# Decode mLSTM state update: outer product moved from masked matmuls to a row spread plus a ScalarE scale

A Trainium2 kernel in raw Bass, reviewed for correctness before it was run.

## The reference

~~~python
import jax, jax.numpy as jnp
from jax import lax
import numpy as np
D_MODEL = 1024
BATCH = 1
SEQ = 2048
DEPTH = 2
DEC_BATCH = 8
DEC_SEQ = 1
PAST_LEN = 8192
PAGE_SIZE = 128
MIX_WIDTH = D_MODEL
A_HEADS = 8
A_HEAD_DIM = MIX_WIDTH // 2 // A_HEADS
A_WIDTH = A_HEADS * A_HEAD_DIM
Q_BLOCK = 128
B_GROUPS = 8
B_WIDTH = MIX_WIDTH - A_WIDTH
B_GROUP_DIM = B_WIDTH // B_GROUPS
B_CHUNK = 128
C_HEADS = 4
C_WIDTH = MIX_WIDTH
C_HEAD_DIM = C_WIDTH // C_HEADS
C_CHUNK = 128
CONV_W = 4
N_ATTN_LAYERS = (DEPTH + 1) // 2
N_MLSTM_LAYERS = DEPTH // 2
EVEN_COLS = 4 * A_WIDTH + A_HEADS + 3 * B_WIDTH
ODD_COLS = 3 * C_WIDTH + 2 * C_HEADS
EPS = 1e-6
kernel_name = "fox_gmlp_mlstm_hybrid_step"
F32 = jnp.float32
def _split(x, sizes):
    out, o = [], 0
    for s in sizes:
        out.append(x[..., o:o + s])
        o += s
    return out
def rmsnorm(x, g):
    xf = x.astype(F32)
    return (xf * lax.rsqrt(jnp.mean(xf * xf, -1, keepdims=True) + EPS) * g).astype(x.dtype)
def fox_block(q, k, v, cq, ck, qpos, kpos):
    s = jnp.einsum('bqhd,bkhd->bhqk', q, k).astype(F32) * (q.shape[-1] ** -0.5)
    s = s + cq.swapaxes(1, 2)[:, :, :, None] - ck.swapaxes(1, 2)[:, :, None, :]
    s = jnp.where(kpos[None, :] <= qpos[:, None], s, -jnp.inf)
    p = jax.nn.softmax(s, axis=-1)
    return jnp.einsum('bhqk,bkhd->bqhd', p.astype(v.dtype), v)
def fox_prompt(q, k, v, logf):
    B, S, H, Dh = q.shape
    c = jnp.cumsum(logf, axis=1)
    nb = S // Q_BLOCK
    kpos = jnp.arange(S)
    qb = q.reshape(B, nb, Q_BLOCK, H, Dh).swapaxes(0, 1)
    cb = c.reshape(B, nb, Q_BLOCK, H).swapaxes(0, 1)
    def one_block(args):
        i, qi, ci = args
        return fox_block(qi, k, v, ci, c, i * Q_BLOCK + jnp.arange(Q_BLOCK), kpos)
    out = lax.map(one_block, (jnp.arange(nb), qb, cb))
    return out.swapaxes(0, 1).reshape(B, S, H, Dh)
def fox_sample(q, k, v, logf, kc, vc, lfc, page_table):
    DB, T, H, Dh = q.shape
    past = page_table.shape[1] * kc.shape[1]
    k_all = jnp.concatenate([kc[page_table].reshape(DB, past, H, Dh).astype(k.dtype), k], 1)
    v_all = jnp.concatenate([vc[page_table].reshape(DB, past, H, Dh).astype(v.dtype), v], 1)
    lf_all = jnp.concatenate([lfc[page_table].reshape(DB, past, H).astype(F32), logf], 1)
    c = jnp.cumsum(lf_all, axis=1)
    return fox_block(q, k_all, v_all, c[:, past:], c, past + jnp.arange(T), jnp.arange(past + T))
def gmlp_mix(v, w_s, b_s):
    B, L, _ = v.shape
    n = -(-L // B_CHUNK)
    vp = jnp.pad(v, ((0, 0), (0, n * B_CHUNK - L), (0, 0)))
    vc = vp.reshape(B, n, B_CHUNK, B_GROUPS, B_GROUP_DIM)
    w = jnp.tril(w_s)
    y = jnp.einsum('gts,bnsgc->bntgc', w, vc) + b_s.T[None, None, :, :, None]
    return y.reshape(B, n * B_CHUNK, B_WIDTH)[:, :L]
def even_mixer(h, g, w_in, b_f, ln_g, ln_b, w_s, b_s, w_out, past):
    B, L, _ = h.shape
    xn = rmsnorm(h, g)
    q, k, v, fg, za, u, vb, zb = _split(xn @ w_in, (A_WIDTH, A_WIDTH, A_WIDTH, A_HEADS, A_WIDTH, B_WIDTH, B_WIDTH, B_WIDTH))
    q = q.reshape(B, L, A_HEADS, A_HEAD_DIM)
    k = k.reshape(B, L, A_HEADS, A_HEAD_DIM)
    v = v.reshape(B, L, A_HEADS, A_HEAD_DIM)
    logf = jax.nn.log_sigmoid(fg.astype(F32) + b_f)
    if past is None:
        att = fox_prompt(q, k, v, logf)
    else:
        att = fox_sample(q, k, v, logf, *past)
    ya = att.reshape(B, L, A_WIDTH) * jax.nn.silu(za)
    u = jax.nn.gelu(u, approximate=False)
    vf = jax.nn.gelu(vb, approximate=False).astype(F32)
    mu = jnp.mean(vf, -1, keepdims=True)
    var = jnp.mean((vf - mu) ** 2, -1, keepdims=True)
    vn = ((vf - mu) * lax.rsqrt(var + EPS) * ln_g + ln_b).astype(h.dtype)
    yb = u * gmlp_mix(vn, w_s, b_s) * jax.nn.silu(zb)
    y = jnp.concatenate([ya, yb], -1) @ w_out
    return (h + y).astype(h.dtype), (k, v, logf, vn)
def causal_conv(x, buf, w, b):
    L = x.shape[1]
    xp = jnp.concatenate([buf.astype(x.dtype), x], 1)
    y = b + sum(xp[:, j:j + L] * w[j] for j in range(CONV_W))
    return y, xp[:, xp.shape[1] - (CONV_W - 1):]
def mlstm_chunkwise(q, k, v, log_i, log_f, C0, n0, m0):
    B, L, H, D = q.shape
    Lc = C_CHUNK if L % C_CHUNK == 0 else L
    nc = L // Lc
    def to_chunks(a):
        return a.reshape(B, nc, Lc, *a.shape[2:]).swapaxes(0, 1)
    xs = tuple(map(to_chunks, (q.astype(F32) * (D ** -0.5), k.astype(F32), v.astype(F32), log_i, log_f)))
    causal = jnp.tril(jnp.ones((Lc, Lc), bool))
    def step(carry, inp):
        C, n, m = carry
        qc, kc, vc, ic, fc = inp
        bT = jnp.cumsum(fc, axis=1).swapaxes(1, 2)
        iT = ic.swapaxes(1, 2)
        Dm = jnp.where(causal, bT[:, :, :, None] - bT[:, :, None, :] + iT[:, :, None, :], -jnp.inf)
        prior = bT + m[:, :, None]
        mt = jnp.maximum(prior, jnp.max(Dm, -1))
        W = jnp.exp(Dm - mt[..., None])
        a = jnp.exp(prior - mt)
        Sm = W * jnp.einsum('bthd,bshd->bhts', qc, kc)
        num = jnp.einsum('bhts,bshd->bthd', Sm, vc) + a.swapaxes(1, 2)[..., None] * jnp.einsum('bthk,bhkv->bthv', qc, C)
        den = jnp.sum(Sm, -1) + a * jnp.einsum('bthk,bhk->bht', qc, n)
        den = jnp.maximum(jnp.abs(den), jnp.exp(-mt))
        hc = num / den.swapaxes(1, 2)[..., None]
        m_new = mt[:, :, -1]
        wl = jnp.exp(bT[:, :, -1:] - bT + iT - m_new[..., None])
        a_l = jnp.exp(prior[:, :, -1] - m_new)
        C_new = a_l[..., None, None] * C + jnp.einsum('bhs,bshk,bshv->bhkv', wl, kc, vc)
        n_new = a_l[..., None] * n + jnp.einsum('bhs,bshk->bhk', wl, kc)
        return (C_new, n_new, m_new), hc
    (C, n, m), hs = lax.scan(step, (C0.astype(F32), n0.astype(F32), m0.astype(F32)), xs)
    return hs.swapaxes(0, 1).reshape(B, L, H, D), C, n, m
def mlstm_mixer(h, g, w_in, b_i, b_f, cw, cb, wq, wk, wv, ng, skip, w_out, C0, n0, m0, buf):
    B, L, _ = h.shape
    xn = rmsnorm(h, g)
    xc, z, o, ig, fg = _split(xn @ w_in, (C_WIDTH, C_WIDTH, C_WIDTH, C_HEADS, C_HEADS))
    xconv, new_buf = causal_conv(xc, buf, cw, cb)
    xconv = jax.nn.silu(xconv)
    xh = xconv.reshape(B, L, C_HEADS, C_HEAD_DIM)
    q = jnp.einsum('blhd,hde->blhe', xh, wq)
    k = jnp.einsum('blhd,hde->blhe', xh, wk)
    v = jnp.einsum('blhd,hde->blhe', xc.reshape(B, L, C_HEADS, C_HEAD_DIM), wv)
    log_i = ig.astype(F32) + b_i
    log_f = jax.nn.log_sigmoid(fg.astype(F32) + b_f)
    hc, C, n, m = mlstm_chunkwise(q, k, v, log_i, log_f, C0, n0, m0)
    mu = jnp.mean(hc, -1, keepdims=True)
    var = jnp.mean((hc - mu) ** 2, -1, keepdims=True)
    hn = ((hc - mu) * lax.rsqrt(var + EPS)).reshape(B, L, C_WIDTH) * ng
    y = (jax.nn.sigmoid(o) * hn + skip * xconv) * jax.nn.silu(z)
    return (h + y @ w_out).astype(h.dtype), (C, n, m, new_buf)
def setup_inputs(seed: int = 0) -> dict:
    key = jax.random.key(seed)
    keys = iter(jax.random.split(key, 48))
    def rnd(shape, scale=1.0, shift=0.0):
        return jax.random.normal(next(keys), shape, F32) * scale + shift
    n_pages = PAST_LEN // PAGE_SIZE
    n_used = DEC_BATCH * n_pages
    n_phys = n_used + max(1, n_used // 4)
    perm = jax.random.permutation(next(keys), n_phys)
    page_table = perm[:n_used].reshape(DEC_BATCH, n_pages).astype(jnp.int32)
    LA, LC = N_ATTN_LAYERS, N_MLSTM_LAYERS
    return {
        "x_prompt": rnd((BATCH, SEQ, D_MODEL)),
        "x_sample": rnd((DEC_BATCH, DEC_SEQ, D_MODEL)),
        "cache_k": rnd((LA, n_phys, PAGE_SIZE, A_HEADS, A_HEAD_DIM)),
        "cache_v": rnd((LA, n_phys, PAGE_SIZE, A_HEADS, A_HEAD_DIM)),
        "cache_logf": jax.nn.log_sigmoid(rnd((LA, n_phys, PAGE_SIZE, A_HEADS), 1.0, 3.0)),
        "state_c": rnd((LC, DEC_BATCH, C_HEADS, C_HEAD_DIM, C_HEAD_DIM), 0.1),
        "state_n": rnd((LC, DEC_BATCH, C_HEADS, C_HEAD_DIM), 0.1),
        "state_m": rnd((LC, DEC_BATCH, C_HEADS), 0.5),
        "state_conv": rnd((LC, DEC_BATCH, CONV_W - 1, C_WIDTH)),
        "page_table": page_table,
        "norm_g": rnd((DEPTH, D_MODEL), 0.02, 1.0),
        "final_g": rnd((D_MODEL,), 0.02, 1.0),
        "even_w_in": rnd((LA, D_MODEL, EVEN_COLS), D_MODEL ** -0.5),
        "even_b_f": rnd((LA, A_HEADS), 0.5, 3.0),
        "gmlp_ln_g": rnd((LA, B_WIDTH), 0.02, 1.0),
        "gmlp_ln_b": rnd((LA, B_WIDTH), 0.02),
        "gmlp_w_s": rnd((LA, B_GROUPS, B_CHUNK, B_CHUNK), B_CHUNK ** -0.5),
        "gmlp_b_s": rnd((LA, B_GROUPS, B_CHUNK), 0.02, 1.0),
        "even_w_out": rnd((LA, MIX_WIDTH, D_MODEL), MIX_WIDTH ** -0.5),
        "odd_w_in": rnd((LC, D_MODEL, ODD_COLS), D_MODEL ** -0.5),
        "odd_b_i": rnd((LC, C_HEADS), 0.1),
        "odd_b_f": jnp.linspace(3.0, 6.0, C_HEADS, dtype=F32)[None, :] + rnd((LC, C_HEADS), 0.1),
        "conv_w": rnd((LC, CONV_W, C_WIDTH), CONV_W ** -0.5),
        "conv_b": rnd((LC, C_WIDTH), 0.02),
        "mlstm_w_q": rnd((LC, C_HEADS, C_HEAD_DIM, C_HEAD_DIM), C_HEAD_DIM ** -0.5),
        "mlstm_w_k": rnd((LC, C_HEADS, C_HEAD_DIM, C_HEAD_DIM), C_HEAD_DIM ** -0.5),
        "mlstm_w_v": rnd((LC, C_HEADS, C_HEAD_DIM, C_HEAD_DIM), C_HEAD_DIM ** -0.5),
        "mlstm_norm_g": rnd((LC, C_WIDTH), 0.02, 1.0),
        "mlstm_skip": rnd((LC, C_WIDTH), 0.02, 1.0),
        "odd_w_out": rnd((LC, C_WIDTH, D_MODEL), C_WIDTH ** -0.5),
    }
def reference(x_prompt, x_sample, cache_k, cache_v, cache_logf, state_c, state_n, state_m, state_conv, page_table,
              norm_g, final_g, even_w_in, even_b_f, gmlp_ln_g, gmlp_ln_b, gmlp_w_s, gmlp_b_s, even_w_out,
              odd_w_in, odd_b_i, odd_b_f, conv_w, conv_b, mlstm_w_q, mlstm_w_k, mlstm_w_v, mlstm_norm_g,
              mlstm_skip, odd_w_out):
    hp, hs = x_prompt, x_sample
    kp, vp, lp, ks, vs, ls, chv = [], [], [], [], [], [], []
    cp, np_, mp, bp, cs, ns, ms, bs = [], [], [], [], [], [], [], []
    for l in range(DEPTH):
        j = l // 2
        if l % 2 == 0:
            ew = (norm_g[l], even_w_in[j], even_b_f[j], gmlp_ln_g[j], gmlp_ln_b[j], gmlp_w_s[j], gmlp_b_s[j], even_w_out[j])
            hp, (k1, v1, lf1, _) = even_mixer(hp, *ew, past=None)
            hs, (k2, v2, lf2, vb2) = even_mixer(hs, *ew, past=(cache_k[j], cache_v[j], cache_logf[j], page_table))
            kp.append(k1); vp.append(v1); lp.append(lf1)
            ks.append(k2); vs.append(v2); ls.append(lf2); chv.append(vb2)
        else:
            ow = (norm_g[l], odd_w_in[j], odd_b_i[j], odd_b_f[j], conv_w[j], conv_b[j], mlstm_w_q[j], mlstm_w_k[j],
                  mlstm_w_v[j], mlstm_norm_g[j], mlstm_skip[j], odd_w_out[j])
            B = hp.shape[0]
            C0 = jnp.zeros((B, C_HEADS, C_HEAD_DIM, C_HEAD_DIM), F32)
            n0 = jnp.zeros((B, C_HEADS, C_HEAD_DIM), F32)
            m0 = jnp.zeros((B, C_HEADS), F32)
            buf0 = jnp.zeros((B, CONV_W - 1, C_WIDTH), hp.dtype)
            hp, (c1, n1, m1, b1) = mlstm_mixer(hp, *ow, C0, n0, m0, buf0)
            hs, (c2, n2, m2, b2) = mlstm_mixer(hs, *ow, state_c[j], state_n[j], state_m[j], state_conv[j])
            cp.append(c1); np_.append(n1); mp.append(m1); bp.append(b1)
            cs.append(c2); ns.append(n2); ms.append(m2); bs.append(b2)
    y_prompt = rmsnorm(hp, final_g)
    y_sample = rmsnorm(hs, final_g)
    return (y_prompt, y_sample,
            jnp.stack(kp), jnp.stack(vp), jnp.stack(lp),
            jnp.stack(ks), jnp.stack(vs), jnp.stack(ls), jnp.stack(chv),
            jnp.stack(cp), jnp.stack(np_), jnp.stack(mp), jnp.stack(bp),
            jnp.stack(cs), jnp.stack(ns), jnp.stack(ms), jnp.stack(bs))
_drawn_inputs = setup_inputs
def setup_inputs(seed=0):
    import zlib
    import numpy as np
    out = dict(_drawn_inputs(seed))
    spreads = {}
    factors = {'cache_logf': 3.339,
     'final_g': 7.994,
     'gmlp_ln_g': 10.692,
     'gmlp_ln_b': 9.316,
     'gmlp_b_s': 7.104,
     'mlstm_norm_g': 42.682,
     'mlstm_skip': 35.59}
    for name, (base, spread) in spreads.items():
        noise = np.random.default_rng([zlib.crc32(name.encode()), seed]).standard_normal(out[name].shape)
        drawn = base * np.exp(spread * noise) if base else spread * noise
        out[name] = __import__('jax').numpy.asarray(drawn.astype(out[name].dtype))
    for name, factor in factors.items():
        out[name] = (out[name] * factor).astype(out[name].dtype)
    return out
~~~

## The kernel before

This version passed the check below.

Parts that the change does not touch are left out, as marked.

~~~python
import concourse.bass as bass
from concourse import mybir
from contextlib import ExitStack
F32 = mybir.dt.float32
BF16 = mybir.dt.bfloat16
I32 = mybir.dt.int32
ALU = mybir.AluOpType
ACT = mybir.ActivationFunctionType
AX = mybir.AxisListType
P = 128
D = 1024
KC = D // P
SEQ = 2048
NT = SEQ // P
NB = 8
PAGES = 64
N_PHYS = 640
AH, AD = 8, 64
AW = AH * AD
BW = 512
BG = 8
CH, CD = 4, 256
CW = CH * CD
EVEN_COLS = 4 * AW + AH + 3 * BW
ODD_COLS = 3 * CW + 2 * CH
EPS = 1e-6
NEG = -1e30
COL = {"q": 0, "k": AW, "v": 2 * AW, "fg": 3 * AW, "za": 3 * AW + AH, "u": 4 * AW + AH,
       "vb": 4 * AW + AH + BW, "zb": 4 * AW + AH + 2 * BW}
LEAD = 2
# ... lines 31 to 42 left out
class Scope:
# ... lines 44 to 51 left out
    def sb(self, name, shape, dt=F32):
        return self.stack.enter_context(self.nc.sbuf_tensor(f"{self.tag}_{name}", shape, dt))
    def ps(self, name, shape=(P, 512), dt=F32):
        return self.stack.enter_context(self.nc.psum_tensor(f"{self.tag}_{name}", list(shape), dt))
    def sem(self, name):
        self.taken.append(self.nc.alloc_semaphore(name=f"{self.tag}_{name}"))
# ... lines 58 to 60 left out
def even_project(nc, io, keep):
    with ExitStack() as stack:
# ... lines 63 to 87 left out
        TR = [s.ps(f"TR{i}") for i in range(2)]
        PJ = [s.ps(f"PJ{i}") for i in range(4)]
        MX = s.ps("MX")
        SM = s.ps("SM")
        BANK = {"vb": PJ[0], "u": PJ[1], "zb": PJ[2], "za": PJ[3], "q": PJ[0], "k": PJ[1], "v": PJ[2]}
        SBANK = {"vb": PJ[0], "u": PJ[1], "zb": PJ[2], "za": PJ[3], "q": TR[0], "k": TR[1], "v": MX}
        w_s_in = xT[1]
        with ExitStack() as st2:
# ... lines 96 to 122 left out
            def _(pool):
                nc.gpsimd.memset(keep["ident"][:], 0.0).then_inc(const, 1)
                nc.gpsimd.memset(keep["ones"][:], 1.0).then_inc(const, 1)
                nc.gpsimd.memset(keep["minus_half"][:], -0.5).then_inc(const, 1)
# ... lines 127 to 132 left out
                nc.gpsimd.affine_select(out=keep["ident"][:], in_=keep["ident"][:], compare_op=ALU.not_equal,
                                        fill=1.0, base=0, pattern=[[-1, P]], channel_multiplier=1).then_inc(const, 1)
                nc.gpsimd.affine_select(out=keep["ident_bf"][:], in_=keep["ident_bf"][:], compare_op=ALU.not_equal,
                                        fill=1.0, base=0, pattern=[[-1, P]], channel_multiplier=1).then_inc(const, 1)
                nc.gpsimd.affine_select(out=keep["upto"][:], in_=keep["ones"][:], compare_op=ALU.is_ge,
                                        fill=0.0, base=0, pattern=[[1, P]], channel_multiplier=-1).then_inc(const, 1)
                nc.gpsimd.affine_select(out=keep["after"][:], in_=keep["ones"][:], compare_op=ALU.is_gt,
                                        fill=0.0, base=0, pattern=[[-1, P]], channel_multiplier=1).then_inc(const, 1)
                nc.gpsimd.affine_select(out=keep["mask_bf"][:], in_=keep["mask_bf"][:], compare_op=ALU.is_ge,
                                        fill=NEG, base=0, pattern=[[-1, P]], channel_multiplier=1).then_inc(const, 1)
                nc.gpsimd.affine_select(out=keep["maskT_bf"][:], in_=keep["maskT_bf"][:], compare_op=ALU.is_ge,
                                        fill=-NEG, base=0, pattern=[[1, P]], channel_multiplier=-1).then_inc(const, 1)
                pool.wait_ge(loads["ws"], 16)
                nc.gpsimd.affine_select(out=w_s_in[:], in_=w_s_in[:], compare_op=ALU.is_ge, fill=0.0, base=0,
                                        pattern=[[0, BG], [-1, P]], channel_multiplier=1).then_inc(step.sem, 1)
                step.wait(pool, "meansq")
                nc.gpsimd.tensor_scalar(msq[0:NB, :], ssq[0:NB, :], 1.0 / D, EPS, ALU.mult, ALU.add).then_inc(step.sem, 1)
# ... lines 150 to 236 left out
        with ExitStack() as st2:
# ... lines 238 to 247 left out
            GROUPS = 16
            USES = GROUPS // 4
# ... lines 250 to 298 left out
            def _(act):
# ... lines 300 to 315 left out
                def body(t, pair, r, last):
# ... lines 317 to 326 left out
                    wait_stage(act, st["p_zb"], t)
                    nc.scalar.activation(thb[:], BANK["zb"][:], ACT.Tanh, scale=0.5).then_inc(st["a_zb"], 1)
                    wait_stage(act, st["p_za"], t)
                    wait_stage(act, st["gza"], t, back=1)
                    nc.scalar.activation(tha[:], BANK["za"][:], ACT.Tanh, scale=0.5).then_inc(st["a_za"], 1)
                    for n, buf, scale in (("q", q_sb, AD ** -0.5), ("k", k_sb, 1.0), ("v", v_sb, 1.0)):
                        wait_stage(act, st[f"p_{n}"], t)
                        wait_dma(act, out[n], t, back=1)
                        nc.scalar.activation(buf[:], BANK[n][:], ACT.Copy, scale=scale).then_inc(st[f"a_{n}"], 1)
                        wait_stage(act, st[f"a_{n}"], t)
                        act.dma_start(io[f"{n}_prompt"][bass.ds(t * P, P), :], buf[:]).then_inc(out[n], 16)
# ... lines 338 to 459 left out
def decode_softmax(nc, io, keep):
    HG = AH * PAGES
    with ExitStack() as st:
# ... lines 463 to 477 left out
        B = [s.ps(f"B{i}") for i in range(8)]
# ... lines 479 to 490 left out
        def _(sp):
            with nc.allow_non_contiguous_dma(reason="512 page numbers"):
                sp.dma_start(idx[:], io["page_table"].rearrange("b g -> (b g)").rearrange("(i p) -> p i", p=P)).then_inc(loads["idx"], 16)
            for k in range(KC):
                sp.dma_start(keep["w_out"][:, k, :], io["even_w_out"][k * P:(k + 1) * P, :]).then_inc(keep["w_out_in"], 16)
            sp.wait_ge(step.sem, step.names.index("logf") + 1)
            with nc.allow_non_contiguous_dma(reason="gates are eight wide"):
                sp.dma_start(io["logf_prompt"].rearrange("(t p) h -> p t h", p=P), plf[:]).then_inc(outs, 16)
                sp.dma_start(io["logf_sample"], slf[:]).then_inc(outs, 16)
            sp.wait_ge(step.sem, step.names.index("self") + 1)
            sp.dma_start(io["self_row"], keep["s_self"][:]).then_inc(stored, 16)
            sp.wait_ge(stored, 16)
# ... lines 503 to 524 left out
        def _(act):
# ... lines 526 to 528 left out
            nc.scalar.activation(pz[:], pz[:], ACT.Exp, scale=-1.0)
            nc.scalar.activation(sz[:], sz[:], ACT.Exp, scale=-1.0).then_inc(step.sem, 1)
            step.wait(act, "ln")
            nc.scalar.activation(pz[:], pz[:], ACT.Ln, bias=1.0)
# ... lines 533 to 539 left out
            step.wait(act, "negc")
            nc.scalar.activation(keep["negc"][:].rearrange("p t h -> p h t"), B[0][:, 0:P].rearrange("p (h t) -> p h t", t=NT), ACT.Copy, scale=-1.0).then_inc(step.sem, 1)
            step.wait(act, "exps")
            nc.scalar.activation(flat, flat, ACT.Exp).then_inc(step.sem, 1)
        @block.vector
        def _(dve):
# ... lines 546 to 572 left out
            step.wait(dve, "diag")
            nc.vector.tensor_scalar(diag[:], keep["ident"][0:NB * AH, 0:NB * AH], mx1[:], None, ALU.mult).then_inc(step.sem, 1)
            step.wait(dve, "minus")
            nc.vector.tensor_tensor(flat, flat, B[2][:, 0:NB * AH].unsqueeze(2).to_broadcast([P, NB * AH, PAGES + 1]), ALU.subtract).then_inc(step.sem, 1)
# ... lines 577 to 583 left out
        def _(pe):
# ... lines 585 to 596 left out
            nc.tensor.matmul(B[0][:, 0:P], keep["upto"][:], plf_h[:].rearrange("p h t -> p (h t)"), start=True, stop=False)
            nc.tensor.matmul(B[0][:, 0:P], keep["ones"][:], pincl[:], start=False, stop=True).then_inc(step.sem, 1)
            step.wait(pe, "turn_max")
            nc.tensor.transpose(B[1][0:NB * AH, 0:P], mx[:], keep["ident"][:]).then_inc(step.sem, 1)
            step.wait(pe, "spread")
            nc.tensor.matmul(B[2][:, 0:NB * AH], keep["ones"][0:NB * AH, :], diag[:], start=True, stop=True).then_inc(step.sem, 1)
            step.wait(pe, "spread_sums")
            nc.tensor.matmul(B[3][:, 0:NB * AH], keep["ones"][:], mx[:], start=True, stop=True).then_inc(step.sem, 1)
def attend(nc, io, keep):
    with ExitStack() as st:
        s = Scope(nc, st, "at")
        w_out, w_in = keep["w_out"], keep["w_out_in"]
        KT = s.sb("KT", [AD + 1, AH, SEQ])
        V = s.sb("V", [P, NT, AW])
        QT = s.sb("QT", [AD + 1, AH, P])
# ... lines 612 to 627 left out
        S = s.ps("S", (P, SEQ))
        T = [s.ps(f"T{i}") for i in range(2)]
        O = s.ps("O")
        Y = s.ps("Y")
# ... lines 632 to 650 left out
        C = 2
# ... lines 652 to 657 left out
        HALVED = 8
        HALF = 1024
# ... lines 660 to 786 left out
        def _(dve):
# ... lines 788 to 790 left out
            def maximum(t, h, r):
                dve.wait_ge(exped, before(t, h - 1))
                for k, (lo, hi, _) in enumerate(parts(t, r)):
                    dve.wait_ge(scored, before(t, h) + (k + 1))
                    if t < HALVED:
                        nc.vector.tensor_reduce(nmax[r][:], S[:, lo:hi], AX.X, ALU.max, negate=True).then_inc(maxed, 1)
                    else:
                        nc.vector.tensor_reduce(part[r][:, k:k + 1], S[:, lo:hi], AX.X, ALU.max, negate=True).then_inc(parted, 1)
                if t >= HALVED:
                    dve.wait_ge(parted, h * 2 + ((t - HALVED) * 2 * AH + 2))
# ... lines 801 to 974 left out
        with ExitStack() as st2:
# ... lines 976 to 983 left out
            def _(sp):
                sp.dma_start(rows, io["s_mixed"]).then_inc(load, 16)
                sp.dma_start(xs, io["x_sample"]).then_inc(load, 16)
                sp.dma_start(vs, io["v_sample"].rearrange("b (h d) -> b h d", h=AH)).then_inc(load, 16)
                sp.wait_ge(step.sem, len(step.names))
                sp.dma_start(io["h1_sample"], xs).then_inc(stored, 16)
# ... lines 990 to 995 left out
            def _(dve):
                nc.vector.tensor_copy(attT, keep["s_dec"][:, 0:4 * NB].rearrange("p (b c) -> p c b", c=4)).then_inc(step.sem, 1)
                dve.wait_ge(load, 48)
                step.wait(dve, "self_v")
                nc.vector.tensor_tensor(v3(own), vs, keep["s_self"][:].unsqueeze(2).to_broadcast([NB, AH, AD]), ALU.mult).then_inc(step.sem, 1)
                step.wait(dve, "add_v")
                nc.vector.tensor_tensor(own, own, T[0][0:NB, :], ALU.add).then_inc(step.sem, 1)
# ... lines 1003 to 1021 left out
def mlstm(nc, io, keep):
    with ExitStack() as st:
# ... lines 1024 to 1032 left out
        B = [bank_scope.ps(f"B{i}") for i in range(8)]
        w_final_in = s.sem("w_final_in")
        GATES = 3 * CW
        A1 = CD + 1
        with ExitStack() as st2:
# ... lines 1038 to 1060 left out
            M = s2.sb("M", [CH, P])
# ... lines 1062 to 1073 left out
            INTER, INTRA = (5, 0, 7, 1), (6, 2, 3, 4)
            UPD = INTER + INTRA
# ... lines 1076 to 1112 left out
            def _(pool):
# ... lines 1114 to 1122 left out
                nc.gpsimd.affine_select(out=sel[:], in_=sel[:], compare_op=ALU.not_equal, fill=1.0, base=0,
                                        pattern=[[-1, CH], [0, P]], channel_multiplier=1).then_inc(const, 1)
                pool.wait_ge(loads, 16 * 10)
                nc.gpsimd.tensor_tensor(ngh[:], ngh[:], keep["half"][:].to_broadcast([P, D]), ALU.mult).then_inc(const, 1)
# ... lines 1127 to 1140 left out
            def _(act):
                act.dma_start(g_row[:], io["norm_g"][1, :].partition_broadcast(P)).then_inc(loads, 16)
                act.dma_start(ngh[:], io["norm_c"].partition_broadcast(P)).then_inc(loads, 16)
                act.dma_start(skiph[:], io["skip"].partition_broadcast(P)).then_inc(loads, 16)
                act.dma_start(b_if[:, 0:CH], io["odd_b_i"].partition_broadcast(P)).then_inc(loads, 16)
                act.dma_start(b_if[:, CH:2 * CH], io["odd_b_f"].partition_broadcast(P)).then_inc(loads, 16)
# ... lines 1147 to 1164 left out
                def body(t, first=False, last=False):
# ... lines 1166 to 1185 left out
                    wait_stage(act, q["d_cv2"], t)
                    nc.scalar.activation(th[:], cv[:], ACT.Tanh, scale=0.5).then_inc(q["a_th"], 1)
                    wait_stage(act, q["p_o"], t)
                    wait_stage(act, q["d_A"], t, back=1)
# ... lines 1190 to 1195 left out
                    wait_stage(act, q["a_abs"], t)
                    nc.scalar.activation(e4[:], e4[:], ACT.Exp, scale=-1.0).then_inc(q["a_e"], 1)
                    wait_stage(act, q["a_e"], t)
                    nc.scalar.activation(e4[:], e4[:], ACT.Ln, bias=1.0).then_inc(q["a_ln"], 1)
# ... lines 1200 to 1231 left out
                    for h in range(CH):
                        wait_stage(act, q["p_inter"], t, per_tile=4, nth=h + 1)
                        wait_stage(act, q["d_num"], t, back=1, per_tile=4)
                        nc.scalar.activation(inter[:, h, :], B[INTER[h]][:, 0:A1], ACT.Identity, scale=dd[:, h:h + 1]).then_inc(q["a_inter"], 1)
                tiles(act, body)
            @block.vector
# ... lines 1238 to 1341 left out
            def _(pe):
# ... lines 1343 to 1352 left out
                def body(t, first=False, last=False):
# ... lines 1354 to 1377 left out
                    for banks, wt_, stage in (((4, 5), wq, "p_q"), ((6, 7), wk, "p_k")):
                        if stage == "p_k":
                            wait_stage(pe, q["d_lf"], t)
                            nc.tensor.matmul(B[2][:, 8:12], keep["upto"][:], lf[:], start=True, stop=True)
                            nc.tensor.matmul(B[2][:, 12:16], keep["ones"][:], lf[:], start=True, stop=True)
                            nc.tensor.matmul(B[2][0:CH, 16:17], lf[:], keep["ones"][:, 0:1], start=True, stop=True).then_inc(q["p_cum"], 1)
                            wait_stage(pe, q["d_sz"], t)
                        for n in range(8):
# ... lines 1386 to 1395 left out
                    wait_stage(pe, q["d_gg"], t)
                    nc.tensor.transpose(B[2][0:CH, 32:32 + P], gg[:], keep["ident"][:]).then_inc(q["p_gT"], 1)
                    wait_stage(pe, q["a_q"], t)
                    for h in range(CH):
# ... lines 1400 to 1407 left out
                    for h in range(CH):
                        nc.tensor.matmul(B[3][:, h * P:(h + 1) * P], sel[:, h, :], M[:], start=True, stop=True)
                        nc.tensor.matmul(B[3][:, h * P:(h + 1) * P], keep["ident_bf"][:], keep["maskT_bf"][:], start=False, stop=True, skip_group_check=True)
                    nc.tensor.transpose(B[2][:, 20:24], M[:], keep["ident"][0:CH, 0:CH]).then_inc(q["p_M"], 1)
                    wait_stage(pe, q["d_skip"], t)
                    for h in range(CH):
# ... lines 1414 to 1429 left out
                    for h in range(CH):
                        nc.tensor.matmul(B[INTRA[h]][:, 0:A1], smT[:, h, :], va[:, h, :], start=True, stop=True).then_inc(q["p_intra"], 1)
                    for n in range(8):
                        h, c = n // 2, n % 2
                        if n < 4:
                            wait_stage(pe, q["a_inter"], t, per_tile=4, nth=n + 1)
                        else:
                            wait_stage(pe, q["d_num"], t, per_tile=4, nth=n - 3)
                        nc.tensor.matmul(B[UPD[n]][:, 0:A1], kw[:, h * CD + c * P:h * CD + (c + 1) * P], va[:, h, :], start=True, stop=True).then_inc(q["p_c"], 1)
                tiles(pe, body)
        with ExitStack() as st2:
# ... lines 1441 to 1443 left out
            tap = s2.sb("tap", [NB, 4, D])
            xT, cT, xcT = (s2.sb(n, [P, KC, NB]) for n in ("xT", "cT", "xcT"))
            qTm = s2.sb("qTm", [P, KC, NB, NB])
            eye = s2.sb("eye", [P, NB, NB])
            SLOTS = 6
            C = ([s2.sb(f"C{i}", [P, 2, CD])[:] for i in range(SLOTS // 2)]
                 + [w[:, i, D:D + 2 * CD].rearrange("p (c v) -> p c v", c=2) for i in range(SLOTS // 2)])
            ad = s2.sb("ad", [NB, NB, CH])
            a_bc = s2.sb("a_bc", [P, NB * CH])
            ssq, msq, rstd = (s2.sb(n, [NB, 1]) for n in ("ssq", "msq", "rstd"))
            g8 = s2.sb("g8", [NB, 8])
            e4, lf, m4, pr, mt, qk, qn, smw, den, dinv, var4, rs4 = (s2.sb(n, [NB, CH]) for n in (
                "e4", "lf", "m4", "pr", "mt", "qk", "qn", "smw", "den", "dinv", "var4", "rs4"))
            dd = s2.sb("dd", [NB, 12])
            st6, mv = s2.sb("st6", [NB, CH, 6]), s2.sb("mv", [NB, CH, 2])
            xload, load, nload, stored, eyed = (s2.sem(n) for n in ("xload", "load", "nload", "stored", "eyed"))
            c_in = [s2.sem(f"c_in{i}") for i in range(SLOTS)]
            c_out = [s2.sem(f"c_out{i}") for i in range(SLOTS)]
            masked, crossed, updated = s2.sem("masked"), s2.sem("crossed"), s2.sem("updated")
            step = Chain(s2.sem("step"), (
                "square msq rstd xn turn xT project gates sz g8 abs exp ln lf prior mt dd edd "
                "taps add0 add1 add2 add3 cth cs turn_c cT qkv qkv_out qk1 qk2 qn2 smw aqn den absd dmax dinv "
                "wk an nn turn_q qTm ad spread a_bc loop n1 n2 n3 hc st mv var rs hn A B skip E y").split())
            n = xs
            kw, tmp, th = tap[:, 1, :], tap[:, 2, :], tap[:, 3, :]
            km = [tap[:, 0, :], tap[:, 3, :]]
            h4 = lambda ap: ap.rearrange("p (h v) -> p h v", h=CH)
            wide = lambda ap: ap.unsqueeze(2).to_broadcast([NB, CH, CD])
            block = st2.enter_context(nc.Block())
            PAIRS = [(b, h) for b in range(NB) for h in range(CH)]
            @block.sync
            def _(sp):
                sp.dma_start(xs[:], io["h1_sample"]).then_inc(xload, 16)
                sp.dma_start(buf[:], io["state_conv"]).then_inc(load, 16)
                sp.dma_start(m4[:], io["state_m"]).then_inc(load, 16)
                sp.dma_start(acc[:], io["conv_b"].partition_broadcast(NB)).then_inc(load, 16)
                for j in range(4):
                    sp.dma_start(tap[:, j, :], io["conv_w"][j, :].partition_broadcast(NB)).then_inc(load, 16)
                state = io["state_c"].rearrange("(n c p) v -> n p c v", c=2, p=P)
                new = io["c_sample"].rearrange("(n c p) v -> n p c v", c=2, p=P)
                for i in range(SLOTS // 2):
                    sp.dma_start(C[i], state[i]).then_inc(c_in[i], 16)
                sp.wait_ge(step.sem, step.names.index("turn") + 1)
                sp.dma_start(n[:], io["state_n"]).then_inc(nload, 16)
                sp.wait_ge(step.sem, step.names.index("project") + 1)
                for i in range(SLOTS // 2, SLOTS):
                    sp.dma_start(C[i], state[i]).then_inc(c_in[i], 16)
                for k in range(KC):
                    sp.dma_start(w[:, k, 0:D], io["odd_w_out"][k * P:(k + 1) * P, :]).then_inc(w_final_in, 16)
                sp.wait_ge(step.sem, step.names.index("mt") + 1)
                sp.dma_start(io["m_sample"], mt[:]).then_inc(stored, 16)
                sp.wait_ge(step.sem, step.names.index("gates") + 1)
                sp.dma_start(io["conv_sample"][:, 0:2, :], buf[:, 1:3, :]).then_inc(stored, 16)
                sp.dma_start(io["conv_sample"][:, 2, :], xc[:]).then_inc(stored, 16)
                sp.wait_ge(step.sem, step.names.index("nn") + 1)
                sp.dma_start(io["n_sample"], n[:]).then_inc(stored, 16)
                for i in range(len(PAIRS)):
                    sp.wait_ge(updated, i + 1)
                    sp.dma_start(new[i], C[i % SLOTS]).then_inc(c_out[i % SLOTS], 16)
                    old = i - SLOTS // 2
                    if old >= 0 and old + SLOTS < len(PAIRS):
                        sp.wait_ge(c_out[old % SLOTS], 16 * (old // SLOTS + 1))
                        sp.dma_start(C[old % SLOTS], state[old + SLOTS]).then_inc(c_in[old % SLOTS], 16)
                for i in range(SLOTS):
                    sp.wait_ge(c_out[i], 16 * len(PAIRS[i::SLOTS]))
                sp.wait_ge(step.sem, len(step.names))
                sp.dma_start(io["y2_sample"], sz[:]).then_inc(stored, 16)
                sp.wait_ge(stored, 16 * 5)
            @block.gpsimd
            def _(pool):
                nc.gpsimd.memset(eye[:], 0.0).then_inc(eyed, 1)
                pool.wait_ge(eyed, 1)
                nc.gpsimd.affine_select(out=eye[:], in_=eye[:], compare_op=ALU.not_equal, fill=1.0, base=0,
                                        pattern=[[1, NB], [-1, NB]], channel_multiplier=0).then_inc(eyed, 1)
                step.wait(pool, "rstd")
                nc.gpsimd.tensor_tensor(rstd[:], msq[:], keep["minus_half"][0:NB, :], ALU.pow).then_inc(step.sem, 1)
                step.wait(pool, "rs")
                nc.gpsimd.tensor_tensor(rs4[:], var4[:], keep["minus_half"][0:NB, :].to_broadcast([NB, CH]), ALU.pow).then_inc(step.sem, 1)
            @block.scalar
            def _(act):
                act.wait_ge(xload, 16)
                nc.scalar.activation(qs[:], xs[:], ACT.Square, accum_out=ssq[:]).then_inc(step.sem, 1)
                step.wait(act, "xT")
                nc.scalar.activation(xT[:], B[0][:, 0:KC * NB].rearrange("p (k b) -> p k b", b=NB), ACT.Copy).then_inc(step.sem, 1)
                step.wait(act, "gates")
                for m in range(2):
                    nc.scalar.activation(xc[:, 512 * m:512 * m + 512], B[1 + m][0:NB, :], ACT.Copy)
                    nc.scalar.activation(sz[:, 512 * m:512 * m + 512], B[3 + m][0:NB, :], ACT.Tanh, scale=0.5)
                    op = nc.scalar.activation(tho[:, 512 * m:512 * m + 512], B[5 + m][0:NB, :], ACT.Tanh, scale=0.5)
                op.then_inc(step.sem, 1)
                step.wait(act, "abs")
                nc.scalar.activation(e4[:], g8[:, CH:2 * CH], ACT.Abs).then_inc(step.sem, 1)
                step.wait(act, "exp")
                nc.scalar.activation(e4[:], e4[:], ACT.Exp, scale=-1.0).then_inc(step.sem, 1)
                step.wait(act, "ln")
                nc.scalar.activation(e4[:], e4[:], ACT.Ln, bias=1.0).then_inc(step.sem, 1)
                step.wait(act, "edd")
                nc.scalar.activation(dd[:], dd[:], ACT.Exp).then_inc(step.sem, 1)
                step.wait(act, "cth")
                nc.scalar.activation(th, acc[:], ACT.Tanh, scale=0.5).then_inc(step.sem, 1)
                step.wait(act, "cT")
                nc.scalar.activation(cT[:], B[0][:, 0:KC * NB].rearrange("p (k b) -> p k b", b=NB), ACT.Copy, scale=0.5)
                nc.scalar.activation(xcT[:], B[0][:, KC * NB:2 * KC * NB].rearrange("p (k b) -> p k b", b=NB), ACT.Copy).then_inc(step.sem, 1)
                step.wait(act, "qkv_out")
                for m in range(2):
                    nc.scalar.activation(qs[:, 512 * m:512 * m + 512], B[1 + m][0:NB, :], ACT.Copy, scale=CD ** -0.5)
                    nc.scalar.activation(ks[:, 512 * m:512 * m + 512], B[3 + m][0:NB, :], ACT.Copy)
                    op = nc.scalar.activation(vs[:, 512 * m:512 * m + 512], B[5 + m][0:NB, :], ACT.Copy)
                op.then_inc(step.sem, 1)
            @block.vector
            def _(dve):
                V = nc.vector
                def do(name, make):
                    step.wait(dve, name)
                    make().then_inc(step.sem, 1)
                do("msq", lambda: V.tensor_scalar(msq[:], ssq[:], 1.0 / D, EPS, ALU.mult, ALU.add))
                do("xn", lambda: V.scalar_tensor_tensor(xs[:], xs[:], rstd[:], g_row[0:NB, :], ALU.mult, ALU.mult))
                step.wait(dve, "sz")
                for m in range(2):
                    op = V.scalar_tensor_tensor(sz[:, 512 * m:512 * m + 512], sz[:, 512 * m:512 * m + 512], 1.0, B[3 + m][0:NB, :], ALU.add, ALU.mult)
                op.then_inc(step.sem, 1)
                do("g8", lambda: V.tensor_tensor(g8[:], B[7][0:NB, 0:8], b_if[0:NB, :], ALU.add))
                do("lf", lambda: V.scalar_tensor_tensor(lf[:], g8[:, CH:2 * CH], 0.0, e4[:], ALU.min, ALU.subtract))
                dve.wait_ge(load, 16 * 7)
                do("prior", lambda: V.tensor_tensor(pr[:], lf[:], m4[:], ALU.add))
                do("mt", lambda: V.tensor_tensor(mt[:], pr[:], g8[:, 0:CH], ALU.max))
                step.wait(dve, "dd")
                V.tensor_tensor(dd[:, 0:4], g8[:, 0:CH], mt[:], ALU.subtract)
                V.tensor_tensor(dd[:, 4:8], pr[:], mt[:], ALU.subtract)
                V.tensor_scalar(dd[:, 8:12], mt[:], -1.0, None, ALU.mult).then_inc(step.sem, 1)
                step.wait(dve, "taps")
                dve.wait_ge(load, 16 * 7)
                for j in range(3):
                    V.tensor_tensor(tap[:, j, :], tap[:, j, :], buf[:, j, :], ALU.mult)
                V.tensor_tensor(tap[:, 3, :], tap[:, 3, :], xc[:], ALU.mult).then_inc(step.sem, 1)
                for j in range(4):
                    do(f"add{j}", lambda: V.tensor_tensor(acc[:], acc[:], tap[:, j, :], ALU.add))
# ... lines 1581 to 1583 left out
                V.tensor_tensor(tmp, qs[:], ks[:], ALU.mult)
                V.tensor_tensor(th, qs[:], n[:], ALU.mult).then_inc(step.sem, 1)
                do("qk2", lambda: V.tensor_reduce(qk[:], h4(tmp), AX.X, ALU.add))
                do("qn2", lambda: V.tensor_reduce(qn[:], h4(th), AX.X, ALU.add))
                do("smw", lambda: V.tensor_tensor(smw[:], qk[:], dd[:, 0:4], ALU.mult))
                do("aqn", lambda: V.tensor_tensor(qn[:], qn[:], dd[:, 4:8], ALU.mult))
                do("den", lambda: V.tensor_tensor(den[:], smw[:], qn[:], ALU.add))
                do("absd", lambda: V.scalar_tensor_tensor(den[:], den[:], -1.0, den[:], ALU.mult, ALU.max))
                do("dmax", lambda: V.tensor_tensor(den[:], den[:], dd[:, 8:12], ALU.max))
                do("dinv", lambda: V.reciprocal(dinv[:], den[:]))
                do("wk", lambda: V.tensor_tensor(h4(kw), h4(ks[:]), wide(dd[:, 0:4]), ALU.mult))
                do("an", lambda: V.tensor_tensor(h4(n[:]), h4(n[:]), wide(dd[:, 4:8]), ALU.mult))
                do("nn", lambda: V.tensor_tensor(n[:], n[:], kw, ALU.add))
                dve.wait_ge(eyed, 2)
                step.wait(dve, "qTm")
                for k in range(KC):
                    op = V.tensor_tensor(qTm[:, k, :, :], B[0][:, k * NB:(k + 1) * NB].unsqueeze(2).to_broadcast([P, NB, NB]), eye[:], ALU.mult)
                op.then_inc(step.sem, 1)
                do("ad", lambda: V.tensor_tensor(ad[:], dd[:, 4:8].unsqueeze(1).to_broadcast([NB, NB, CH]),
                                                 keep["ident"][0:NB, 0:NB].unsqueeze(2).to_broadcast([NB, NB, CH]), ALU.mult))
                do("a_bc", lambda: V.tensor_copy(a_bc[:], B[7][:, 0:NB * CH]))
                def mask(b):
                    V.tensor_scalar(km[b % 2], kw, keep["ident"][0:NB, b:b + 1], None, ALU.mult).then_inc(masked, 1)
                for i, (b, h) in enumerate(PAIRS):
                    if i == 0:
                        step.wait(dve, "loop")
                        mask(0)
                    dve.wait_ge(crossed, i + 1)
                    if h == 0 and b + 1 < NB:
                        mask(b + 1)
                    op = V.scalar_tensor_tensor(C[i % SLOTS].rearrange("p c v -> p (c v)"), C[i % SLOTS].rearrange("p c v -> p (c v)"),
                                                a_bc[:, i:i + 1], B[5 + i % 3][:], ALU.mult, ALU.add)
                    op.then_inc(updated, 1)
                dve.wait_ge(updated, len(PAIRS))
                dve.sem_inc(step.sem, 1)
                step.wait(dve, "n1")
                for h in range(CH):
                    op = V.tensor_scalar(qs[:, h * CD:(h + 1) * CD], B[1 + h][0:NB, 0:CD], dd[:, 4 + h:5 + h], None, ALU.mult)
                op.then_inc(step.sem, 1)
                do("n2", lambda: V.tensor_tensor(h4(vs[:]), h4(vs[:]), wide(smw[:]), ALU.mult))
                do("n3", lambda: V.tensor_tensor(qs[:], qs[:], vs[:], ALU.add))
                do("hc", lambda: V.tensor_tensor(h4(qs[:]), h4(qs[:]), wide(dinv[:]), ALU.mult))
                step.wait(dve, "st")
                for h in range(CH):
                    op = V.bn_stats(st6[:, h, :], qs[:, h * CD:(h + 1) * CD])
                op.then_inc(step.sem, 1)
                step.wait(dve, "mv")
                for h in range(CH):
                    op = V.bn_aggr(mv[:, h, :], st6[:, h, :])
                op.then_inc(step.sem, 1)
                do("var", lambda: V.tensor_scalar(var4[:], mv[:, :, 1], 1.0, EPS, ALU.mult, ALU.add))
                step.wait(dve, "hn")
                for h in range(CH):
                    op = V.tensor_scalar(qs[:, h * CD:(h + 1) * CD], qs[:, h * CD:(h + 1) * CD], mv[:, h, 0:1], rs4[:, h:h + 1], ALU.subtract, ALU.mult)
# ... lines 1638 to 1644 left out
            def _(pe):
# ... lines 1646 to 1652 left out
                    for k in range(KC):
                        nc.tensor.matmul(B[1 + j][0:NB, :], xT[:, k, :], w[:, k, 512 * j:512 * j + 512], start=k == 0, stop=k == KC - 1)
                for k in range(KC):
                    op = nc.tensor.matmul(B[7][0:NB, 0:8], xT[:, k, :], w[:, k, GATES:GATES + 8], start=k == 0, stop=k == KC - 1)
                op.then_inc(step.sem, 1)
                step.wait(pe, "turn_c")
                for j, src in enumerate((acc, xc)):
                    for k in range(KC):
                        op = nc.tensor.transpose(B[0][:, (j * KC + k) * NB:(j * KC + k + 1) * NB], src[:, k * P:(k + 1) * P], ident8)
                op.then_inc(step.sem, 1)
                step.wait(pe, "qkv")
                for j, (src, wt_) in enumerate(((cT, wq), (cT, wk), (xcT, wv))):
                    for h in range(CH):
                        for c in range(2):
                            op = nc.tensor.matmul(B[1 + 2 * j + h // 2][0:NB, (h % 2) * CD:(h % 2 + 1) * CD], src[:, 2 * h + c, :], wt_[:, h, c, :],
                                                  start=c == 0, stop=c == 1)
                op.then_inc(step.sem, 1)
                step.wait(pe, "turn_q")
                for k in range(KC):
                    op = nc.tensor.transpose(B[0][:, k * NB:(k + 1) * NB], qs[:, k * P:(k + 1) * P], ident8)
                op.then_inc(step.sem, 1)
                step.wait(pe, "spread")
                nc.tensor.matmul(B[7][:, 0:NB * CH], keep["ones"][0:NB, :], ad[:].rearrange("p b h -> p (b h)"), start=True, stop=True).then_inc(step.sem, 1)
                for i, (b, h) in enumerate(PAIRS):
                    pe.wait_ge(c_in[i % SLOTS], 16 * (i // SLOTS + 1))
                    pe.wait_ge(masked, b + 1)
                    if i >= 3:
                        pe.wait_ge(updated, i - 2)
                    for c in range(2):
                        nc.tensor.matmul(B[1 + h][0:NB, 0:CD], qTm[:, 2 * h + c, b, :], C[i % SLOTS][:, c, :], start=b == 0 and c == 0, stop=b == NB - 1 and c == 1)
                    for c in range(2):
                        op = nc.tensor.matmul(B[5 + i % 3][:, c * CD:(c + 1) * CD], km[b % 2][:, h * CD + c * P:h * CD + (c + 1) * P], vs[:, h * CD:(h + 1) * CD],
                                              start=True, stop=True)
                    op.then_inc(crossed, 1)
        bank_stack.close()
        finish(nc, io, keep, w[:, :, 0:D], w_final_in)
def finish(nc, io, keep, w, w_in):
    LAST = NT
    with ExitStack() as st:
        s = Scope(nc, st, "fi")
        g_row = s.sb("g_row", [P, D])
        y = [s.sb(f"y{i}", [P, D]) for i in range(2)]
        h = [s.sb(f"h{i}", [P, D]) for i in range(2)]
        yT = [s.sb(f"yT{i}", [P, KC, P]) for i in range(2)]
        o = [s.sb(f"o{i}", [P, D]) for i in range(2)]
        ssq, msq, rstd = (s.sb(n, [P, 1]) for n in ("ssq", "msq", "rstd"))
        T = [s.ps(f"T{i}") for i in range(4)]
        O = [s.ps(f"O{i}") for i in range(4)]
        loads = s.sem("loads")
        ld = s.sems("y0 y1 h0 h1")
        out = s.sems("o0 o1")
        q = s.sems("turned yT projected summed ssq msq rstd normed")
# ... lines 1705 to 1805 left out
def build(nc, ins, outs):
    def scratch(name, shape):
        return nc.dram_tensor(f"scratch_{name}", shape, F32, kind="Internal").ap()
# ... lines 1809 to 1868 left out
_INS = ['x_prompt', 'x_sample', 'cache_k', 'cache_v', 'cache_logf', 'state_c', 'state_n', 'state_m', 'state_conv', 'page_table',
# ... lines 1870 to 1872 left out
_OUTS = [("y_prompt", (1, 2048, 1024)), ("y_sample", (8, 1, 1024)),
# ... lines 1874 to 1878 left out
def kernel(**inputs):
# ... lines 1880 to 1885 left out
    for name in _INS:
        a = _np.ascontiguousarray(inputs[name])
        arrays[f"in_{name}_dram"] = a
        ins[name] = nc.dram_tensor(f"in_{name}_dram", a.shape, _mybir.dt.from_np(a.dtype), kind="ExternalInput").ap()
    for name, shape in _OUTS:
        outs[name] = nc.dram_tensor(f"out_{name}_dram", shape, _mybir.dt.float32, kind="ExternalOutput").ap()
# ... lines 1892 to 1895 left out
~~~

## The change

For each of the 32 (batch, head) pairs, the decode step needs the outer product of the weighted key and the value, added to the decayed state. The new code turns the weighted keys once into columns `wkT`. For each batch it spreads one value row over all 128 partitions with a one-hot matmul, and ScalarE then scales that row by the key column into a small ring `fresh`. The tensor engine no longer runs two masked products per pair, and VectorE no longer builds masks or reads PSUM in the loop.

~~~diff
--- before.py
+++ after.py
@@ -1458,16 +1458,20 @@
             st6, mv = s2.sb("st6", [NB, CH, 6]), s2.sb("mv", [NB, CH, 2])
             xload, load, nload, stored, eyed = (s2.sem(n) for n in ("xload", "load", "nload", "stored", "eyed"))
             c_in = [s2.sem(f"c_in{i}") for i in range(SLOTS)]
             c_out = [s2.sem(f"c_out{i}") for i in range(SLOTS)]
-            masked, crossed, updated = s2.sem("masked"), s2.sem("crossed"), s2.sem("updated")
+            spread_v, read, crossed, updated = (s2.sem(n) for n in ("spread_v", "read", "crossed", "updated"))
+            row_ready = s2.sem("row_ready")
             step = Chain(s2.sem("step"), (
                 "square msq rstd xn turn xT project gates sz g8 abs exp ln lf prior mt dd edd "
                 "taps add0 add1 add2 add3 cth cs turn_c cT qkv qkv_out qk1 qk2 qn2 smw aqn den absd dmax dinv "
-                "wk an nn turn_q qTm ad spread a_bc loop n1 n2 n3 hc st mv var rs hn A B skip E y").split())
+                "wk an nn turn_q qTm wkT ad spread a_bc loop n1 n2 n3 hc st mv var rs hn A B skip E y").split())
             n = xs
             kw, tmp, th = tap[:, 1, :], tap[:, 2, :], tap[:, 3, :]
-            km = [tap[:, 0, :], tap[:, 3, :]]
+            row = tap[:, 0, :].rearrange("p (b n) -> p b n", b=NB)
+            wkT = s2.sb("wkT", [P, KC * NB])
+            fresh = [w[:, i, D + 2 * CD:D + 4 * CD] for i in range(3)]
+            VB = [(B[5], B[6]), (B[7], B[0])]
             h4 = lambda ap: ap.rearrange("p (h v) -> p h v", h=CH)
             wide = lambda ap: ap.unsqueeze(2).to_broadcast([NB, CH, CD])
             block = st2.enter_context(nc.Block())
             PAIRS = [(b, h) for b in range(NB) for h in range(CH)]
@@ -1516,8 +1520,13 @@
                 nc.gpsimd.affine_select(out=eye[:], in_=eye[:], compare_op=ALU.not_equal, fill=1.0, base=0,
                                         pattern=[[1, NB], [-1, NB]], channel_multiplier=0).then_inc(eyed, 1)
                 step.wait(pool, "rstd")
                 nc.gpsimd.tensor_tensor(rstd[:], msq[:], keep["minus_half"][0:NB, :], ALU.pow).then_inc(step.sem, 1)
+                pool.wait_ge(step.sem, step.names.index("add0") + 1)
+                nc.gpsimd.memset(row, 0.0).then_inc(row_ready, 1)
+                pool.wait_ge(row_ready, 1)
+                nc.gpsimd.affine_select(out=row, in_=row, compare_op=ALU.not_equal, fill=1.0, base=0,
+                                        pattern=[[-1, NB], [0, P]], channel_multiplier=1).then_inc(row_ready, 1)
                 step.wait(pool, "rs")
                 nc.gpsimd.tensor_tensor(rs4[:], var4[:], keep["minus_half"][0:NB, :].to_broadcast([NB, CH]), ALU.pow).then_inc(step.sem, 1)
             @block.scalar
             def _(act):
@@ -1549,8 +1558,19 @@
                     nc.scalar.activation(qs[:, 512 * m:512 * m + 512], B[1 + m][0:NB, :], ACT.Copy, scale=CD ** -0.5)
                     nc.scalar.activation(ks[:, 512 * m:512 * m + 512], B[3 + m][0:NB, :], ACT.Copy)
                     op = nc.scalar.activation(vs[:, 512 * m:512 * m + 512], B[5 + m][0:NB, :], ACT.Copy)
                 op.then_inc(step.sem, 1)
+                act.wait_ge(step.sem, step.names.index("loop"))
+                for i, (b, h) in enumerate(PAIRS):
+                    if h == 0:
+                        act.wait_ge(spread_v, b + 1)
+                    if i >= 3:
+                        act.wait_ge(updated, i - 2)
+                    v = VB[b % 2][h // 2][:, (h % 2) * CD:(h % 2 + 1) * CD]
+                    for c in range(2):
+                        k = (2 * h + c) * NB + b
+                        op = nc.scalar.activation(fresh[i % 3][:, c * CD:(c + 1) * CD], v, ACT.Identity, scale=wkT[:, k:k + 1])
+                    op.then_inc(crossed, 1)
             @block.vector
             def _(dve):
                 V = nc.vector
                 def do(name, make):
@@ -1598,24 +1618,20 @@
                 step.wait(dve, "qTm")
                 for k in range(KC):
                     op = V.tensor_tensor(qTm[:, k, :, :], B[0][:, k * NB:(k + 1) * NB].unsqueeze(2).to_broadcast([P, NB, NB]), eye[:], ALU.mult)
                 op.then_inc(step.sem, 1)
+                do("wkT", lambda: V.tensor_copy(wkT[:], B[0][:, KC * NB:2 * KC * NB]))
                 do("ad", lambda: V.tensor_tensor(ad[:], dd[:, 4:8].unsqueeze(1).to_broadcast([NB, NB, CH]),
                                                  keep["ident"][0:NB, 0:NB].unsqueeze(2).to_broadcast([NB, NB, CH]), ALU.mult))
                 do("a_bc", lambda: V.tensor_copy(a_bc[:], B[7][:, 0:NB * CH]))
-                def mask(b):
-                    V.tensor_scalar(km[b % 2], kw, keep["ident"][0:NB, b:b + 1], None, ALU.mult).then_inc(masked, 1)
                 for i, (b, h) in enumerate(PAIRS):
-                    if i == 0:
-                        step.wait(dve, "loop")
-                        mask(0)
                     dve.wait_ge(crossed, i + 1)
-                    if h == 0 and b + 1 < NB:
-                        mask(b + 1)
+                    dve.wait_ge(read, i + 1)
                     op = V.scalar_tensor_tensor(C[i % SLOTS].rearrange("p c v -> p (c v)"), C[i % SLOTS].rearrange("p c v -> p (c v)"),
-                                                a_bc[:, i:i + 1], B[5 + i % 3][:], ALU.mult, ALU.add)
+                                                a_bc[:, i:i + 1], fresh[i % 3], ALU.mult, ALU.add)
                     op.then_inc(updated, 1)
                 dve.wait_ge(updated, len(PAIRS))
+                step.wait(dve, "loop")
                 dve.sem_inc(step.sem, 1)
                 step.wait(dve, "n1")
                 for h in range(CH):
                     op = V.tensor_scalar(qs[:, h * CD:(h + 1) * CD], B[1 + h][0:NB, 0:CD], dd[:, 4 + h:5 + h], None, ALU.mult)
@@ -1667,24 +1683,30 @@
                             op = nc.tensor.matmul(B[1 + 2 * j + h // 2][0:NB, (h % 2) * CD:(h % 2 + 1) * CD], src[:, 2 * h + c, :], wt_[:, h, c, :],
                                                   start=c == 0, stop=c == 1)
                 op.then_inc(step.sem, 1)
                 step.wait(pe, "turn_q")
-                for k in range(KC):
-                    op = nc.tensor.transpose(B[0][:, k * NB:(k + 1) * NB], qs[:, k * P:(k + 1) * P], ident8)
+                for j, src in enumerate((qs, kw)):
+                    for k in range(KC):
+                        op = nc.tensor.transpose(B[0][:, (j * KC + k) * NB:(j * KC + k + 1) * NB], src[:, k * P:(k + 1) * P], ident8)
                 op.then_inc(step.sem, 1)
                 step.wait(pe, "spread")
                 nc.tensor.matmul(B[7][:, 0:NB * CH], keep["ones"][0:NB, :], ad[:].rearrange("p b h -> p (b h)"), start=True, stop=True).then_inc(step.sem, 1)
+                pe.wait_ge(row_ready, 2)
+                pe.wait_ge(step.sem, step.names.index("loop"))
+                def spread_values(b):
+                    if b >= 2:
+                        pe.wait_ge(crossed, CH * (b - 1))
+                    for m in range(2):
+                        op = nc.tensor.matmul(VB[b % 2][m][:], row[:, b, :], vs[:, 512 * m:512 * m + 512], start=True, stop=True)
+                    op.then_inc(spread_v, 1)
+                spread_values(0)
                 for i, (b, h) in enumerate(PAIRS):
+                    if h == 0 and b + 1 < NB:
+                        spread_values(b + 1)
                     pe.wait_ge(c_in[i % SLOTS], 16 * (i // SLOTS + 1))
-                    pe.wait_ge(masked, b + 1)
-                    if i >= 3:
-                        pe.wait_ge(updated, i - 2)
                     for c in range(2):
-                        nc.tensor.matmul(B[1 + h][0:NB, 0:CD], qTm[:, 2 * h + c, b, :], C[i % SLOTS][:, c, :], start=b == 0 and c == 0, stop=b == NB - 1 and c == 1)
-                    for c in range(2):
-                        op = nc.tensor.matmul(B[5 + i % 3][:, c * CD:(c + 1) * CD], km[b % 2][:, h * CD + c * P:h * CD + (c + 1) * P], vs[:, h * CD:(h + 1) * CD],
-                                              start=True, stop=True)
-                    op.then_inc(crossed, 1)
+                        op = nc.tensor.matmul(B[1 + h][0:NB, 0:CD], qTm[:, 2 * h + c, b, :], C[i % SLOTS][:, c, :], start=b == 0 and c == 0, stop=b == NB - 1 and c == 1)
+                    op.then_inc(read, 1)
         bank_stack.close()
         finish(nc, io, keep, w[:, :, 0:D], w_final_in)
 def finish(nc, io, keep, w, w_in):
     LAST = NT
~~~

## The check

The check is the build for the chip, then a run in the instruction-level simulator with its race detector on. The run must end, and the outputs must be finite and agree with the reference within bounds. The ways it can end:

A. it passes
B. a data race: two accesses to the same memory (SBUF, PSUM or DRAM) that nothing orders, a PSUM bank conflict among them
C. a semaphore race: a wait that different increments can meet, or an increment or clear that is not ordered with a wait and can change what the wait sees
D. deadlock or hang: instructions wait on each other for ever, whether the build finds the cycle, the simulator stops, or the run times out
E. NaN or inf turns up in an output or on the way
F. wrong values: finite, but they differ from the reference by more than the check allows
G. a read of memory that was never written or still holds another tile's data, or an access out of bounds
H. the build refuses the kernel: no space, an operand or instruction that the hardware rules do not allow, or a check of the builder such as low-precision accumulation
I. the chip stops the program with an error

## The review, before the run

**Value banks.** `VB = [(B[5], B[6]), (B[7], B[0])]`.
- The old contents are v from `qkv` in B[5] and B[6], the `ad` spread in B[7], and the transposes in B[0]. Their last readers are `qkv_out`, `a_bc`, and `qTm` and `wkT`.
- PE passes `pe.wait_ge(step.sem, step.names.index("loop"))` before its first spread, so all of these reads are complete.
- Reuse starts at b = 2 with `pe.wait_ge(crossed, CH * (b - 1))`. For b = 2 that is 4, which covers pairs 0..3 of batch 0. For b = 7 it is 24, which covers pairs 0..23 and so batch 5.
- ScalarE reads one bank pair while PE fills the other, and the query products stay in B[1..4]. No two engines share a bank. The Trainium skill's PSUM page makes a shared bank and quadrant an error, so this was checked bank by bank.

**`fresh` ring of three.** ScalarE writes pair i after `act.wait_ge(updated, i - 2)`, meaning pairs 0..i-3 are updated. Pair i-3 is the one that last used the slot. VectorE reads after `dve.wait_ge(crossed, i + 1)`, and the increment sits on the second half's activation.

**`fresh` storage.** It is `w[:, i, D + 2 * CD:D + 4 * CD]`, columns 1536..2047. The state slots in `w` take 1024..1535 and the output weights 0..1023, so nothing overlaps. The projection's reads of `w` ended many steps earlier.

**State slots.** PE reads the old state after `c_in`. VectorE overwrites it after `dve.wait_ge(read, i + 1)`, which also carries the DMA ordering. PE lost its `updated` wait, but a slot is refilled only after `updated` and `c_out`, and PE waits on that slot's next `c_in` value.

**`a_bc`.** VectorE no longer waits for `loop` before pair 0. Its first `crossed` comes from ScalarE, which waited for the step count that includes `a_bc`, so the write is ordered transitively.

**`row` in `tap[:, 0, :]`.** GpSimd waits for `index("add0") + 1`, after the last visible use of that tap. The select waits for the memset (`row_ready` 1) and PE waits for 2. The later `tmp`, `th` and `kw` are other slices. The select gives 1 where p equals b, as `sel` did.

**Deadlock.** Before pair 4b PE waits for `crossed` of 4b. That needs only pairs below 4b, whose reads PE has already issued and whose spreads exist. ScalarE's last such pair needs `updated` of 4b-3, which again needs only earlier reads. `spread_v` reaches 8, `read` 32, `crossed` 32 and `updated` 32, each from a single engine. The inserted step `wkT` has exactly one increment, and all indices are looked up by name.

**Indices.** The transpose of kw chunk k lands in `B[0][:, (KC + k) * NB ...]`, so `wkT` column `(2 * h + c) * NB + b` holds `kw[b, h*256 + c*128 + p]`. The value slice is bank h//2 at offset (h%2)*256, which is column h*256 of `vs`. `fresh` is laid out as c, then v, like the flattened state.

**`vs`.** It is rewritten only in `n2`, after `loop`, hence after the last spread.

**Accumulation.** The groups in B[1+h] keep their flags and sit alone in their banks.

**Numerics.** The spread multiplies by one and adds zeros, and the scale is an fp32 product, so the outer product is the same as before. ScalarE already runs `ACT.Identity` with a per-partition `scale=` from PSUM in the prompt path.

**Rules.** Every operand of the changed instructions starts at partition 0, and a matmul output is 512 fp32, one bank. VectorE's two SBUF inputs start in the same quadrant, which the skill's VectorE page asks for.

**Least trust.** SBUF room. `wkT` adds 256 bytes per partition in a scope that already borrows from `w`. Visible tiles plus likely hidden ones come to roughly 205 to 211 thousand bytes, against about 208 KiB (212,992) usable per the skill's SBUF page. 256 bytes should fit, but some allocations are not shown.

Chances: A 0.90, B 0.03, C 0.01, D 0.01, E 0.005, F 0.015, G 0.01, H 0.015, I 0.005.

Forecast: A

## The result

The version passed the check.

## Which parts matter

Each of these was run through the same check:

- the change without its part at lines 1520 to 1553 (from `step.wait(pool, "rs")`) of the kernel before: deadlocked ("DeadlockException: Deadlock detected! / simulate(): machine quiescent with 6 timeline(s) still parked — deadlock: /   core 0 I-21429: parked on SemWait { wait: SyncWait { sync_type: semaphore, id: 121, ant_name: Some("md_updated"), wait_mode: sem_ge_imm, wait_value: Some(1), wait_reg: None }, receive_overhead_ns: 0 }")

## Why

The check passed with its race detector on; the orderings below are read from the code. The slips described are reasoning from the code and were not run.

**State slots, the riskiest place.** Before the change, PE's `crossed` told VectorE two things: the product was ready, and PE had read the old state. Now `crossed` comes from ScalarE, which never touches `C`.

The second meaning moved to `op.then_inc(read, 1)` on PE's last query product and `dve.wait_ge(read, i + 1)` before the in-place update. PE issues that product after `pe.wait_ge(c_in[i % SLOTS], ...)`, so `read` also carries the landing of the load. Without the VectorE wait, the update could precede PE's read or the load itself.

PE's old `updated` wait guarded the three product banks. The slots do not need it, because a refill on the sync queue follows `updated` and `c_out`.

**Value banks.** Batches alternate between `(B[5], B[6])` and `(B[7], B[0])`. `spread_values(b)` waits for `CH * (b - 1)`: 4 for batch 2, which covers pairs 0 to 3, the last readers of that bank pair.

With `CH * (b - 2)` PE could write a bank ScalarE was still reading. With `CH * b` the loop would stop:
- PE calls `spread_values(c)` before its products for pair 4(c-1).
- `crossed` of 4c needs ScalarE to finish pair 4c-1, which waits for `updated` of 4c-3.
- That includes pair 4(c-1), whose update waits for the `read` PE has not yet issued.

**Entry to the loop.** PE waits for `step.names.index("loop")`, which means `a_bc` is done. The `spread` wait alone would cover `wkT`, but not VectorE's read of B[7] in `a_bc`. The first batch-1 spread overwrites that bank.

ScalarE takes the same gate, so its first `crossed` also tells VectorE that its own `a_bc` write is complete. VectorE's separate `loop` wait could therefore move to the end. The Trainium skill's page "VectorE: DVE Perf Modes" says program order alone does not make such a read safe.

**Ring and end of loop.** `fresh` has three slots, and ScalarE waits for `updated` of i-2, which covers pair i-3, the previous user of the slot. VectorE's last `read` wait is 32. It follows all PE spreads, so `n1` may read B[1..4] and `n2` may rewrite `vs`.

**Numbers.** `row` has a one where partition equals batch, so the spread copies one row of `vs`. The transposed chunk 2h+c lands at columns `(2 * h + c) * NB + b` of `wkT`, the index ScalarE uses.

**The run with a part left out.** Leaving out the part of the change at lines 1520 to 1553 takes away both GpSimd's building of `row` and ScalarE's loop, while the waits stay:
- PE meets `pe.wait_ge(row_ready, 2)` after its spread of `ad`, with no increment left to meet it.
- VectorE meets `dve.wait_ge(crossed, i + 1)` after `a_bc`, again with no increment left.
- The sync queue waits for `updated` of 1, which only VectorE's update can raise. This is the wait the message names (`md_updated`, value 1).

That shows the added producers are needed together with the new waits. It does not separate the two removed pieces, and the message names only one of the six parked timelines.

**Not settled.** No run tested the `read` wait, the `crossed` count, the `loop` gates or the ring depth alone. Whether a looser wait would be caught as a race, a collision or a wrong value is not run.

## On a chip

The simulator pass leaves open how exactly the chip's fp32 matmul by a one-hot row reproduces `vs`, and whether the new split is faster; nothing shown settles either. The value banks depend on the semaphores keeping PE and ScalarE apart, since the Trainium skill's page "PSUM — Partial Sum Buffer" says the chip raises an error for a shared bank and quadrant instead of stalling.

## The review in hindsight

The forecast was right. The step that mattered most was naming the wait that lets VectorE overwrite a state slot: "VectorE overwrites it after `dve.wait_ge(read, i + 1)`, which also carries the DMA ordering." The deadlock paragraph, which worked the `crossed` count of 4b back to `updated` of 4b-3, closed the other serious doubt.

The review named SBUF room as the place of least trust, because some allocations were not shown; the build settled it. There is one small gap. For `vs` it said the rewrite comes after `loop`, but left out that the order from PE's spreads to `n2` runs through VectorE's waits in the loop, such as the one for `read` of 32. This did not change the answer.

## What to carry to other kernels

When a producer moves to another engine, list everything its old semaphore implied, including a finished read and a landed load, and find a wait in the new code for each. For a ring shared across engines, work the prefetch wait back through every engine to the instruction it needs, and where the chain leads back to the waiter, check that this instruction stands earlier in the waiter's own code. New waits need their producers in the same change: with the `row` builder and the ScalarE loop removed, the kernel deadlocked.
